# A change to a kernel

A Trainium2 kernel in Tile for eight cores. Each change is traced through the code before it is run; then its result is given, and at the end why.

## The inputs

From the reference program:

~~~python
D_MODEL = 1024
BATCH = 1
SEQ = 1024
DEPTH = 1
ATTN_WIDTH = 512
N_HEADS = 8
HEAD_DIM = 64
N_KV_GROUPS = 2
HEADS_PER_GROUP = N_HEADS // N_KV_GROUPS
KV_WIDTH = N_KV_GROUPS * HEAD_DIM
CMP_LEN = 32
CMP_STRIDE = 16
CMP_HIDDEN = 256
SEL_BLOCK = 64
SEL_TOPN = 16
WINDOW = 512
Q_BLOCK = 64
N_BRANCH = 3
ROPE_THETA = 10000.0
SSM_WIDTH = D_MODEL - ATTN_WIDTH
SSM_GROUP = 16
SSM_GROUPS = SSM_WIDTH // SSM_GROUP
SSM_STATE = 64
SSM_CHUNK = 128
DT_MIN = 1e-3
DT_MAX = 1e-1
EPS = 1e-6
IN_WIDTH = ATTN_WIDTH + 6 * KV_WIDTH + ATTN_WIDTH + N_BRANCH * N_HEADS + 2 * SSM_WIDTH
kernel_name = "hymba_nsa_s5_hybrid"
~~~

The reference program's inputs, by name, type and shape, before any split over the cores:

~~~text
x: bfloat16 [1, 1024, 1024]
c: bfloat16 [1, 1024]
w_ada: bfloat16 [1, 1024, 3072]
b_ada: bfloat16 [1, 3072]
norm_g: bfloat16 [1, 1024]
w_in: bfloat16 [1, 1024, 2840]
q_norm_g: bfloat16 [1, 64]
k_cmp_norm_g: bfloat16 [1, 64]
k_slc_norm_g: bfloat16 [1, 64]
k_win_norm_g: bfloat16 [1, 64]
cmp_pos_k: bfloat16 [1, 32, 64]
cmp_pos_v: bfloat16 [1, 32, 64]
cmp_w1_k: bfloat16 [1, 2048, 256]
cmp_w2_k: bfloat16 [1, 256, 64]
cmp_w1_v: bfloat16 [1, 2048, 256]
cmp_w2_v: bfloat16 [1, 256, 64]
ssm_a_re: bfloat16 [1, 32, 64]
ssm_a_im: bfloat16 [1, 32, 64]
ssm_log_dt: bfloat16 [1, 32]
ssm_b_re: bfloat16 [1, 32, 64, 16]
ssm_b_im: bfloat16 [1, 32, 64, 16]
ssm_c_re: bfloat16 [1, 32, 16, 64]
ssm_c_im: bfloat16 [1, 32, 16, 64]
ssm_d: bfloat16 [1, 512]
glu_w: bfloat16 [1, 512, 512]
glu_b: bfloat16 [1, 512]
w_out: bfloat16 [1, 1024, 1024]
~~~

## The kernel

This version passes the check below. Parts that the changes do not touch are left out, as marked.

~~~python
import math
import ml_dtypes
import numpy as np
import concourse.bass as bass
import concourse.tile as tile
from concourse import mybir
BF = mybir.dt.bfloat16
HF = mybir.dt.float16
F32 = mybir.dt.float32
I32 = mybir.dt.int32
A = mybir.ActivationFunctionType
ALU = mybir.AluOpType
# ... lines 13 to 15 left out
TWO_PI = 6.2831850
# ... lines 17 to 31 left out
def _tables():
# ... lines 33 to 39 left out
    ident = np.eye(128)
# ... lines 41 to 46 left out
def _bc(ap, axis, shape):
    return ap.unsqueeze(axis).to_broadcast(shape)
def kernel(tc, ins, outs):
# ... lines 50 to 52 left out
    ident_t = nc.inline_tensor(ident_np, name="ident_t")
    masks_t = nc.inline_tensor(masks_np, name="masks_t")
    rope_t = nc.inline_tensor(rope_np, name="rope_t")
    pid = nc.sync.partition_id()
    V, G, S_, PE = nc.vector, nc.gpsimd, nc.scalar, nc.tensor
# ... lines 58 to 62 left out
    ):
        def T(shape, dt, name, tag=None):
            return sb.tile(shape, dt, name=name, tag=tag or name)
        def MM(shape, dt, name):
            return pp.tile(shape, dt, name=name, tag="mm", bufs=2)
        def S1(shape, dt, name):
            return pp.tile(shape, dt, name=name, tag="s1", bufs=2)
        def S2(shape, dt, name):
            return pp.tile(shape, dt, name=name, tag="s2", bufs=2)
        def OO(shape, dt, name):
            return pp.tile(shape, dt, name=name, tag="oo", bufs=2)
        modall = T([128, 8, 3], F32, "modall")
        KQ = T([128, 8, 3, 128], HF, "KQ")
# ... lines 76 to 81 left out
        coll = tc.collective(
            replica_groups=[list(range(8))],
            shared_outs=[modall[:], KQ[:], RAW[:], VG[:], UN[:], YR[:], AR[:], OG[:]],
            sems=11,
        )
        with coll as cc, tc.manual_schedule(
            engines={ET.PE, ET.Activation, ET.DVE, ET.Pool, ET.SP}
        ):
            sem = list(cc.sems)
            def a2a(i, dst, src, pat, **kw):
                cc.remote_dma_broadcast_einops(dst, src, remote_sem=sem[i], rearrange=pat, **kw)
                return cc.last_trigger
            ld = nc.sync.dma_start
            def gated(after, **kw):
# ... lines 96 to 121 stand in the diff
            ld(out=rope[:].unsqueeze(1), in_=rope_t[:].rearrange("(n r) f -> n r f", r=8)[:, bass.ds(pid, 1), :])
            g3 = T([128, 3, 64], BF, "g3")
            ld(out=g3[:, 0], in_=ins["q_norm_g"][0:1, :].to_broadcast([128, 64]))
            ld(out=g3[:, 1], in_=ins["k_slc_norm_g"][0:1, :].to_broadcast([128, 64]))
            ld(out=g3[:, 2], in_=ins["k_win_norm_g"][0:1, :].to_broadcast([128, 64]))
            win = ins["w_in"][0].rearrange("(k p) c -> p k c", p=128)
            w_qk = T([128, 8, 1024], BF, "w_qk")
# ... lines 129 to 131 left out
            bre = T([128, 2, 16], BF, "bre")
            bim = T([128, 2, 16], BF, "bim")
            cn = T([16, 2, 4, 64], BF, "cn")
# ... lines 135 to 142 stand in the diff
                ld(out=bre[:], in_=ins["ssm_b_re"][0].rearrange("(q a) p c -> (a p) q c", a=2))
                ld(out=bim[:], in_=ins["ssm_b_im"][0].rearrange("(q a) p c -> (a p) q c", a=2))
                ld(out=cn[:, 0], in_=ins["ssm_c_re"][0].rearrange("g c p -> c g p"))
                ld(out=cn[:, 1], in_=ins["ssm_c_im"][0].rearrange("g c p -> c g p"))
                for k in range(0, 8, 4):
                    ld(out=w_u[:, k:k + 4, :], in_=win[:, k:k + 4, 1792:2328])
                ld(out=w_raw[:], in_=win[:, :, 512:768])
                ld(out=masks[:], in_=masks_t[:])
                for v, nm in enumerate(("k", "v")):
                    ld(out=posn[:, v], in_=ins["cmp_pos_" + nm][0].rearrange("(h l) d -> l h d", h=2))
                for k in range(8):
                    ld(out=dcol[16 * k:16 * k + 16, :], in_=ins["ssm_d"][0].rearrange("(g c) -> c g", c=16))
                ld(out=w_z[:, 0:4, 0:512], in_=win[:, 0:4, 1280:1792])
            one = T([1, 128], BF, "one")
# ... lines 157 to 159 left out
            zrow = T([1, 264], BF, "zrow")
            V.memset(zrow[:], 0.0)
            ones16 = T([128, 128], HF, "ones16")
            V.memset(ones16[:], 1.0)
            mhalf = T([128, 16], F32, "mhalf")
# ... lines 165 to 170 left out
            KR = T([128, 2, 8, 128], HF, "KR")
# ... lines 172 to 181 left out
            def pow_rsqrt(dst, src, scale, eps, P, n, name):
                t = T([P, n], F32, "pw" + name)
                G.tensor_scalar(out=t[:], in0=src, scalar1=scale, scalar2=eps, op0=ALU.mult, op1=ALU.add)
                G.tensor_tensor(out=dst, in0=t[:], in1=mhalf[0:P, 0:n], op=ALU.pow)
            def cmul(dr, di, ar_, ai_, br_, bi_, shape, tag, eng, nbi=None):
# ... lines 187 to 193 left out
                eng.tensor_tensor(out=tc_[:], in0=ar_, in1=bi_ if nbi is None else nbi, op=ALU.mult)
                eng.tensor_tensor(out=td[:], in0=ai_, in1=br_, op=ALU.mult)
                eng.tensor_tensor(out=di, in0=tc_[:], in1=td[:], op=ALU.add if nbi is None else ALU.subtract)
            L = T([128, 2, 2, 16], F32, "L")
# ... lines 198 to 200 left out
            WB = T([128, 2, 2, 128], BF, "WB")
            TT = T([128, 4, 128], BF, "TT")
            sh5 = [128, 2, 8, 16]
# ... lines 204 to 209 stand in the diff
                nr = T([128, 2], F32, "nr")
                G.tensor_scalar(out=nr[:], in0=L[:, 0, :, 6], scalar1=-1.0, scalar2=None, op0=ALU.add)
                ni = L[:, 1, :, 6]
                t1 = T([128, 2], F32, "t1")
                t2 = T([128, 2], F32, "t2")
                den = T([128, 2], F32, "den")
                G.tensor_tensor(out=t1[:], in0=are[:], in1=are[:], op=ALU.mult)
                G.tensor_tensor(out=t2[:], in0=aim[:], in1=aim[:], op=ALU.mult)
# ... lines 218 to 223 stand in the diff
                G.tensor_tensor(out=t2[:], in0=ni, in1=aim[:], op=ALU.mult)
                G.tensor_tensor(out=t1[:], in0=t1[:], in1=t2[:], op=ALU.add)
                G.tensor_tensor(out=fr[:], in0=t1[:], in1=rden[:], op=ALU.mult)
                G.tensor_tensor(out=t1[:], in0=ni, in1=are[:], op=ALU.mult)
                G.tensor_tensor(out=t2[:], in0=nr[:], in1=aim[:], op=ALU.mult)
                G.tensor_tensor(out=t1[:], in0=t1[:], in1=t2[:], op=ALU.subtract)
                G.tensor_tensor(out=fi[:], in0=t1[:], in1=rden[:], op=ALU.mult)
                cmul(bb[:, 0], bb[:, 1], _bc(fr[:], 2, [128, 2, 16]), _bc(fi[:], 2, [128, 2, 16]), bre[:], bim[:],
                     [128, 2, 16], "bbm", G)
            def ssm_ge():
# ... lines 234 to 240 stand in the diff
            def ssm_par2():
                ps_c = MM([128, 4, 16], BF, "ps_c")
                for ri in range(2):
                    for q in range(2):
                        PE.transpose(ps_c[:, 2 * ri + q], cn[:, ri, 2 * q:2 * q + 2].rearrange("c g p -> c (g p)"),
                                     ident[0:16, 0:16])
# ... lines 247 to 253 left out
                for ri in range(2):
                    for q in range(2):
                        PE.transpose(ps_w[:, 2 * ri + q], GE[:, ri, q, 0:8].rearrange("p m c -> p (m c)"), ident[:])
                S_.activation(WB[:].rearrange("p a q f -> p (a q) f"), ps_w[:], A.Copy)
            def ssm_par3():
                ps_t = MM([128, 4, 128], F32, "ps_t")
                for q in range(2):
                    for a in range(2):
                        g = 2 * q + a
                        for j in range(8):
                            for ri in range(2):
                                PE.matmul(ps_t[:, g, 16 * j:16 * j + 16],
# ... lines 266 to 272 stand in the diff
            def ssm_cl():
                f = [T(sh5, F32, f"cl{x}", f"cm{x}") for x in "abcd"]
                Lr, Li = _bc(L[:, 0, :, 8:16], 3, sh5), _bc(L[:, 1, :, 8:16], 3, sh5)
                Cr, Ci = _bc(CC[:, 0], 2, sh5), _bc(CC[:, 1], 2, sh5)
                G.tensor_tensor(out=f[0][:], in0=Lr, in1=Cr, op=ALU.mult)
                G.tensor_tensor(out=f[1][:], in0=Li, in1=Ci, op=ALU.mult)
                G.tensor_tensor(out=f[2][:], in0=Lr, in1=CC2[:].unsqueeze(2).to_broadcast(sh5), op=ALU.mult)
# ... lines 280 to 284 left out
            ch = T([128, 8], F32, "ch")
            V.tensor_scalar(out=ch[:], in0=c8[:], scalar1=0.5, scalar2=None, op0=ALU.mult)
            cth = T([128, 8], F32, "cth")
# ... lines 288 to 293 stand in the diff
            V.tensor_tensor(out=ard[:], in0=are[:], in1=dtt[:], op=ALU.mult)
            mag = T([128, 2, 16], F32, "mag")
            V.tensor_tensor(out=mag[:], in0=_bc(ard[:], 2, [128, 2, 16]), in1=_bc(tau[:], 1, [128, 2, 16]), op=ALU.mult)
            S_.activation(mag[:], mag[:], A.Exp)
            dummy = T([128, 2], F32, "dummy")
            trn = T([128, 2], F32, "trn")
            V.scalar_tensor_tensor(out=trn[:], in0=aim[:], scalar=1.0 / (2.0 * math.pi), in1=dtt[:],
                                   op0=ALU.mult, op1=ALU.mult)
            def frac(dst, src, tmp, eng):
                eng.tensor_scalar(out=tmp, in0=src, scalar1=MAGIC, scalar2=MAGIC, op0=ALU.add, op1=ALU.subtract)
# ... lines 304 to 307 left out
            frac(f1[:], trn[:], tf1[:], V)
            an = T([128, 2, 2, 16], F32, "an")
            V.tensor_tensor(out=an[:, 1], in0=_bc(f1[:], 2, [128, 2, 16]), in1=_bc(tau[:], 1, [128, 2, 16]), op=ALU.mult)
# ... lines 311 to 343 stand in the diff
            ar = T([128, 2, 2, 128], F32, "ar")
            V.tensor_tensor(out=ar[:, 1], in0=_bc(f8[:], 2, [128, 2, 128]), in1=_bc(nn[:], 1, [128, 2, 128]), op=ALU.mult)
# ... lines 346 to 353 stand in the diff
            CG = T([128, 3, 64], F32, "CG")
            G.tensor_tensor(out=CG[:], in0=gf[:], in1=_bc(rope[:, 0:64], 1, [128, 3, 64]), op=ALU.mult)
# ... lines 356 to 362 stand in the diff
            for k in range(8):
                if k % 2:
                    S_.activation(hT[:, k], ps_x[1][:, k // 2], A.Identity, scale=s1[:, k:k + 1], bias=mod[:, k:k + 1])
# ... lines 366 to 374 stand in the diff
            ps_kv = S1([128, 512], F32, "ps_kv")
            for k in range(8):
                PE.matmul(ps_kv[:], hT[:, k], w_qk[:, k, 512:1024], start=(k == 0), stop=(k == 7))
            ps_u = MM([128, 512], F32, "ps_u")
            ps_g = MM([128, 24], F32, "ps_g")
# ... lines 380 to 386 left out
            S_.activation(sq[:].rearrange("p h d -> p (h d)"), ps_q[:], A.Square)
            sk = T([128, 4, 64], F32, "sk", "f1_")
            S_.activation(sk[:].rearrange("p (b h) d -> p b (h d)", b=2), kv4[:, :, 0], A.Square)
            S_.activation(dummy[:, 1:2], mhalf[:, 0:1], A.Exp)
            tq = T([128, 8, 64], F32, "tq", "f2")
            V.tensor_tensor(out=tq[:], in0=q3, in1=_bc(CG[:, 0], 1, [128, 8, 64]), op=ALU.mult)
# ... lines 393 to 395 left out
            pow_rsqrt(hr[:, 0:8], hs[:, 0:8], 1.0, 64e-6, 128, 8, "q")
            uq = T([128, 8, 64], F32, "uq", "f3")
            V.tensor_tensor(out=uq[:, :, 0:32], in0=q3[:, :, 32:64], in1=_bc(SG[:, 0, 0:32], 1, [128, 8, 32]), op=ALU.mult)
# ... lines 399 to 404 stand in the diff
            V.tensor_tensor(out=QB[:, :, 0], in0=q3, in1=_bc(hr[:, 0:8], 2, [128, 8, 64]), op=ALU.mult)
            for b in range(2):
                for g in range(2):
                    S_.activation(VS[:, 4 * g:4 * g + 4, 65 * b:65 * b + 64],
                                  _bc(kv4[:, b, 1, 64 * g:64 * g + 64], 1, [128, 4, 64]), A.Copy)
            gth = T([128, 24], F32, "gth")
            S_.activation(gth[:], ps_g[:], A.Tanh, scale=0.5)
            US = T([128, 8, 64], BF, "US")
            S_.activation(US[:].rearrange("p s f -> p (s f)"), ps_u[:], A.Copy)
# ... lines 414 to 458 left out
            cc.wait_inc(sem[1], 16, acquire=[KQ[:, :, 0]])
            cc.wait_inc(sem[2], 16, acquire=[KQ[64:128, :, 1:3]])
            cc.wait_inc(sem[3], 16, acquire=[UN[:]])
            cc.wait_inc(sem[4], 16, acquire=[VG[:]])
            cc.wait_inc(sem[5], 32, acquire=[RAW[:]])
# ... lines 464 to 469 left out
            for v, nm in enumerate(("k", "v")):
                ld(out=w2[:, v], in_=ins["cmp_w2_" + nm][0].rearrange("(h p) d -> p h d", p=128))
            gkc = T([64, 64], BF, "gkc")
            ld(out=gkc[:], in_=ins["k_cmp_norm_g"][0:1, :].to_broadcast([64, 64]))
            gkq = T([64, 64], F32, "gkq")
            ld(out=w_z[:, :, 512:1024], in_=win[:, :, 2328:2840])
            glub = T([1, 512], BF, "glub")
            ld(out=glub[:], in_=ins["glu_b"][:, :])
            gluw = T([128, 4, 512], BF, "gluw", "wada")
            ld(out=gluw[:], in_=ins["glu_w"][0].rearrange("(k p) c -> p k c", p=128))
            wout = T([128, 8, 1024], BF, "wout", "w_qk")
# ... lines 481 to 510 stand in the diff
                V.tensor_tensor(out=f[2][:], in0=ps_v[:, 1], in1=ROT[:, 0], op=ALU.mult)
                V.tensor_tensor(out=f[3][:], in0=ps_v[:, 0], in1=ROT[:, 1], op=ALU.mult)
                wr = T([128, 2, 128], F32, "wr")
# ... lines 514 to 537 stand in the diff
                        g = 2 * q + a
                        PE.matmul(ps_y[:, g], X[:, g], TT[:, g], start=True, stop=False)
                        for ri in range(2):
                            PE.matmul(ps_y[:, g], SB[:, ri, q], CL[:, ri, q, a].rearrange("p j c -> p (j c)"),
                                      start=False, stop=(ri == 1))
# ... lines 543 to 556 stand in the diff
                                           op0=ALU.add, op1=ALU.mult)
                a2a(6, YR[:], YS[:].rearrange("p j g c -> p j (g c)"), "R p S f -> S p R f")
                cc.wait_inc(sem[6], 16, acquire=[YR[:]])
            cmask, emask, mcmp = masks[:, 0:128], masks[:, 128:256], masks[:, 256:768]
            mx = T([128, 2, 2, 8], F32, "mx")
            HL = T([128, 2, 8, 2], HF, "HL")
            QP = T([64, 8, 128], HF, "QP")
            def relay():
# ... lines 565 to 573 stand in the diff
            def k0_of(b, qt):
                return 0 if b == 0 else max(0, qt - 4)
            def row_max(b, qt, half=0):
# ... lines 577 to 585 left out
                S = S1([128, 512], F32, f"S{b}_{qt}_{half}")
# ... lines 587 to 616 left out
            obank = {}
            def exps(b, q0, i):
                S = S2([128, 512], F32, f"T{b}{q0}_{i}")
# ... lines 620 to 636 left out
                P = rot.tile([128, 512], BF, name=f"P{b}{q0}_{i}", tag="P", bufs=4)
# ... lines 638 to 653 left out
            def combine(o, q0, gate, first, lastg):
                qs = slice(q0, q0 + 4)
                rc = rot.tile([128, 4], F32, name=f"rc{q0}{gate}", tag="rc")
                if gate == 0:
                    V.tensor_scalar(out=rc[:], in0=o[:, :, 64], scalar1=1e-30, scalar2=None, op0=ALU.max)
                    V.reciprocal(rc[:], rc[:])
                else:
                    V.reciprocal(rc[:], o[:, :, 64])
                cf = rot.tile([128, 4], F32, name=f"cf{q0}{gate}", tag="cf")
                V.tensor_tensor(out=cf[:], in0=rc[:], in1=VG[:, qs, 130 + gate], op=ALU.mult)
                dst = acc[:, qs]
                if not first:
                    t = rot.tile([128, 4, 64], F32, name=f"ot{q0}{gate}", tag="ot")
                    dst = t[:]
                V.tensor_tensor(out=dst, in0=o[:, :, 0:64], in1=_bc(cf[:], 2, [128, 4, 64]), op=ALU.mult)
# ... lines 669 to 687 stand in the diff
                V.tensor_tensor(out=hx[:], in0=ps_h[:], in1=hb[:].to_broadcast([128, 4, 64]), op=ALU.add)
                h2 = T([128, 4, 64], F32, "h2")
# ... lines 690 to 703 stand in the diff
                        PE.matmul(ps_kc[:, v], hg[:, 2 * v + h], w2[:, v, h], start=(h == 0), stop=(h == 1))
                vc = T([64, 65], BF, "vc")
                V.memset(vc[:, 64:65], 1.0)
                kq = T([64, 64], F32, "kq")
                kss = T([64, 1], F32, "kss")
# ... lines 709 to 730 stand in the diff
                sc = T([128, 8, 64], F32, "sc", "f2")
# ... lines 732 to 778 stand in the diff
                S_.activation(mT[:, 4:8], ps_mt[:], A.Copy)
            def p1_hi(b):
                return [lambda qt=qt, h=h: row_max(b, qt, h) for qt in (7, 6, 5, 4) for h in range(2)]
            def p1_lo(b):
                return [lambda qt=qt: row_max(b, qt) for qt in (3, 2, 1, 0)]
            def p2(b, q0):
                todo, prev = [], []
                def step(i):
                    new = (b, q0, i, *exps(b, q0, i))
                    if prev:
                        pv(*prev.pop())
                    prev.append(new)
                n = len(PACK[b, q0])
# ... lines 792 to 830 stand in the diff
                cb = slice(512 * b, 512 * b + 512)
                for k in range(4, 8):
# ... lines 833 to 835 left out
            ps_mt = MM([128, 4, 128], BF, "ps_mt0")
            for k in range(4):
                PE.transpose(ps_mt[:, k], MX[:, 128 * k:128 * k + 128], ident[:])
            V.tensor_copy(mT[:, 0:2], ps_mt[:, 0:2])
            S_.activation(mT[:, 2:4], ps_mt[:, 2:4], A.Copy)
            for b in range(2):
# ... lines 842 to 847 left out
                cc.remote_dma_broadcast_einops(OG[:, :, cb], fo[:, cb], remote_sem=sem[8 + b],
                                               repeat="R p f -> S p R f")
            for b in range(2):
                cb = slice(512 * b, 512 * b + 512)
                cc.wait_inc(sem[8 + b], 16, acquire=[OG[:, :, cb]])
# ... lines 853 to 856 left out
~~~

## The check

Each version is built for the chip and then run in the instruction-level simulator with its race detector on. The run must end, and the outputs must be finite and agree with the reference within bounds. A version can fail by a data race, a semaphore race, a deadlock, NaN or inf, wrong values, a read of memory that it has not written, or a refusal by the build. The simulator fills memory that was never written with NaN and refuses most reads of bytes that still belong to an earlier tile. Tile gives a tile its slot at its first write; tiles of one tag take their slots in the order in which the code first writes them, while other ready work may be reordered; a deadlock over slots is found when the kernel is built. The race detector takes semaphore waits and drains, with what follows from them, as order. Queue order serves between TensorE's matmuls and transposes, except in the row-tile case below; on another engine it does not order a compute instruction's write after an earlier compute instruction's read, whatever the distance. It also counts as data races, when nothing orders them, two engines on one PSUM bank and 32-partition quadrant, reads included; two matmuls from different row tiles of one tiling mode into one bank and quadrant; and two Pool instructions in which different Q7 cores both read or both write the same 16 partitions, the cores being counted from each operand's start partition. A wait on an engine's compute instruction covers its earlier compute instructions. Most reads of SBUF or PSUM bytes last written under another tensor's name are refused, padding included.

## Change 1, to the kernel above

~~~diff
--- before.py
+++ after.py
@@ -96,26 +96,25 @@
                 i = ld(**kw)
                 tc.add_manual_dep(i.ins, after.ins.name,
                                   mybir.DependencyInfo(mybir.DependencyClass.Sync, mybir.DependencyReason.DATA))
-            la = nc.scalar.dma_start
             c8 = T([128, 8], BF, "c8")
             ld(out=c8[:], in_=ins["c"][0].rearrange("(p k) -> p k", k=8))
             wada = T([128, 8, 384], BF, "wada")
             for k in range(0, 8, 4):
                 ld(out=wada[:, k:k + 4], in_=ins["w_ada"][0].rearrange("(p k) c -> p k c", k=8)[:, k:k + 4])
+            xo = T([128, 1024], BF, "xo")
+            ld(out=xo[:].unsqueeze(1), in_=ins["x"][0].rearrange("(n r) d -> n r d", r=8)[:, bass.ds(pid, 1), :])
             bada = T([1, 384], BF, "bada")
-            la(out=bada[:], in_=ins["b_ada"][:, :])
+            ld(out=bada[:], in_=ins["b_ada"][:, :])
+            ident = T([128, 128], BF, "ident")
+            ld(out=ident[:], in_=ident_t[:])
             ldt = T([128, 2], BF, "ldt")
             for a in range(2):
-                la(out=ldt[64 * a:64 * a + 64, :],
+                ld(out=ldt[64 * a:64 * a + 64, :],
                    in_=ins["ssm_log_dt"][0].rearrange("(q a) -> a q", a=2)[a:a + 1, :].to_broadcast([64, 2]))
             are = T([128, 2], BF, "are")
-            la(out=are[:], in_=ins["ssm_a_re"][0].rearrange("(q a) p -> (a p) q", a=2))
+            ld(out=are[:], in_=ins["ssm_a_re"][0].rearrange("(q a) p -> (a p) q", a=2))
             aim = T([128, 2], BF, "aim")
-            la(out=aim[:], in_=ins["ssm_a_im"][0].rearrange("(q a) p -> (a p) q", a=2))
-            xo = T([128, 1024], BF, "xo")
-            ld(out=xo[:].unsqueeze(1), in_=ins["x"][0].rearrange("(n r) d -> n r d", r=8)[:, bass.ds(pid, 1), :])
-            ident = T([128, 128], BF, "ident")
-            ld(out=ident[:], in_=ident_t[:])
+            ld(out=aim[:], in_=ins["ssm_a_im"][0].rearrange("(q a) p -> (a p) q", a=2))
             ng = T([128, 8], BF, "ng")
             ld(out=ng[:], in_=ins["norm_g"][0].rearrange("(k p) -> p k", p=128))
             rope = T([128, 128], F32, "rope")
@@ -135,8 +134,9 @@
             dcol = T([128, 4], BF, "dcol")
             posn = T([16, 2, 2, 64], BF, "posn")
             w_z = T([128, 8, 1024], BF, "w_z")
+            ld(out=w_qk[:, 0:2, 0:512], in_=win[:, 0:2, 0:512])
             def loads_mid(after):
-                gated(after, out=w_qk[:, 0:4, 0:512], in_=win[:, 0:4, 0:512])
+                gated(after, out=w_qk[:, 2:4, 0:512], in_=win[:, 2:4, 0:512])
                 ld(out=w_qk[:, 4:8, 0:512], in_=win[:, 4:8, 0:512])
                 for k in range(0, 8, 4):
                     ld(out=w_qk[:, k:k + 4, 512:1024], in_=win[:, k:k + 4, 768:1280])
@@ -204,6 +204,7 @@
             CC = T([128, 2, 2, 16], F32, "CC")
             CC2 = T([128, 2, 16], F32, "CC2")
             bb = T([128, 2, 2, 16], F32, "bb")
+            par = {}
             def ssm_par1():
                 for ri in range(2):
                     G.tensor_tensor(out=L[:, ri], in0=cs16[:, ri], in1=mag[:], op=ALU.mult)
@@ -218,6 +219,9 @@
                 G.tensor_tensor(out=den[:], in0=t1[:], in1=t2[:], op=ALU.add)
                 rden = T([128, 2], F32, "rden")
                 V.reciprocal(rden[:], den[:])
+                par["v"] = (nr, ni, t1, t2, rden)
+            def ssm_par1b():
+                nr, ni, t1, t2, rden = par["v"]
                 fr = T([128, 2], F32, "fr")
                 fi = T([128, 2], F32, "fi")
                 G.tensor_tensor(out=t1[:], in0=nr[:], in1=are[:], op=ALU.mult)
@@ -234,7 +238,9 @@
                 cmul(GE[:, 0, :, 0:8], GE[:, 1, :, 0:8],
                      _bc(L[:, 0, :, 0:8], 3, sh5), _bc(L[:, 1, :, 0:8], 3, sh5),
                      _bc(bb[:, 0], 2, sh5), _bc(bb[:, 1], 2, sh5), sh5, "ge", V)
+            SB = T([128, 2, 2, 128], BF, "SB")
             def ssm_zero():
+                G.memset(SB[:, :, :, 0:1], 0.0)
                 G.memset(CT[:].rearrange("p i q a c -> p (i q a c)"), 0.0)
                 G.memset(CL[:].rearrange("p i q a j c -> p (i q a j c)"), 0.0)
                 G.memset(GE[:].rearrange("p a q m c -> p (a q) (m c)")[:, :, 128:240], 0.0)
@@ -266,7 +272,7 @@
                                           GE[:, ri, q, 7 - j:15 - j].rearrange("p m c -> p (m c)"),
                                           CT[:, 2 * ri, q, a], start=(ri == 0), stop=(ri == 1))
                 dcf = T([128, 4], F32, "dcf")
-                G.tensor_copy(dcf[:], dcol[:])
+                V.tensor_copy(dcf[:], dcol[:])
                 for g in range(4):
                     V.scalar_tensor_tensor(out=TT[:, g], in0=ident[:], scalar=dcf[:, g:g + 1], in1=ps_t[:, g],
                                            op0=ALU.mult, op1=ALU.add)
@@ -288,6 +294,33 @@
             S_.activation(cth[:], c8[:], A.Tanh, scale=0.5)
             cs = T([128, 8], BF, "cs")
             V.scalar_tensor_tensor(out=cs[:], in0=cth[:], scalar=1.0, in1=ch[:], op0=ALU.add, op1=ALU.mult)
+            V.memset(KR[0:2], -16.0)
+            ps_m = MM([128, 3], F32, "ps_m")
+            PE.matmul(ps_m[:], zrow[:, 0:128], zrow[:, 0:3], start=True, stop=False)
+            for k in range(8):
+                for j in range(3):
+                    PE.matmul(ps_m[:, j:j + 1], wada[:, k, 128 * j:128 * j + 128], cs[:, k:k + 1],
+                              start=False, stop=False)
+            for j in range(3):
+                PE.matmul(ps_m[:, j:j + 1], bada[0:1, 128 * j:128 * j + 128], one[0:1, 0:1], start=False, stop=(j == 2))
+            mod3 = T([128, 3], F32, "mod3")
+            mcopy = V.tensor_copy(mod3[:], ps_m[:])
+            loads_mid(mcopy)
+            cc.remote_dma_broadcast_einops(modall[:], mod3[:], remote_sem=sem[0], repeat="R p f -> S p R f")
+            cc.wait_inc(sem[0], 16, acquire=[modall[:]])
+            mod = modall[:].rearrange("p r j -> p (r j)")
+            id16 = T([128, 128], HF, "id16")
+            V.tensor_copy(id16[:], ident[:])
+            xsq = T([128, 1024], BF, "xsq")
+            ss = T([128, 1], F32, "ss")
+            S_.activation(xsq[:], xo[:], A.Square, accum_out=ss[:])
+            rx = T([128, 1], F32, "rx")
+            pow_rsqrt(rx[:], ss[:], 1.0 / 1024, 1e-6, 128, 1, "x")
+            xn = T([128, 1024], HF, "xn")
+            V.tensor_scalar(out=xn[:], in0=xo[:], scalar1=rx[:], scalar2=None, op0=ALU.mult)
+            ps_x = [S2([128, 4, 128], HF, f"ps_x{i}") for i in range(2)]
+            for k in range(8):
+                PE.transpose(ps_x[k % 2][:, k // 2], xn[:, 128 * k:128 * k + 128], id16[:])
             dtt = T([128, 2], F32, "dtt")
             S_.activation(dtt[:], ldt[:], A.Exp)
             ard = T([128, 2], F32, "ard")
@@ -311,33 +344,6 @@
             V.tensor_scalar(out=an[:, 0], in0=an[:, 1], scalar1=0.25, scalar2=None, op0=ALU.add)
             tan = T([128, 2, 2, 16], F32, "tan")
             frac(an[:], an[:], tan[:], V)
-            ps_m = MM([128, 3], F32, "ps_m")
-            PE.matmul(ps_m[:], zrow[:, 0:128], zrow[:, 0:3], start=True, stop=False)
-            for j in range(3):
-                PE.matmul(ps_m[:, j:j + 1], bada[0:1, 128 * j:128 * j + 128], one[0:1, 0:1], start=False, stop=False)
-            for k in range(8):
-                for j in range(3):
-                    PE.matmul(ps_m[:, j:j + 1], wada[:, k, 128 * j:128 * j + 128], cs[:, k:k + 1],
-                              start=False, stop=(k == 7 and j == 2))
-            mod3 = T([128, 3], F32, "mod3")
-            mcopy = V.tensor_copy(mod3[:], ps_m[:])
-            loads_mid(mcopy)
-            cc.remote_dma_broadcast_einops(modall[:], mod3[:], remote_sem=sem[0], repeat="R p f -> S p R f")
-            cc.wait_inc(sem[0], 16, acquire=[modall[:]])
-            mod = modall[:].rearrange("p r j -> p (r j)")
-            id16 = T([128, 128], HF, "id16")
-            V.tensor_copy(id16[:], ident[:])
-            xsq = T([128, 1024], BF, "xsq")
-            ss = T([128, 1], F32, "ss")
-            S_.activation(dummy[:, 0:1], mhalf[:, 0:1], A.Sin)
-            S_.activation(xsq[:], xo[:], A.Square, accum_out=ss[:])
-            rx = T([128, 1], F32, "rx")
-            pow_rsqrt(rx[:], ss[:], 1.0 / 1024, 1e-6, 128, 1, "x")
-            xn = T([128, 1024], HF, "xn")
-            V.tensor_scalar(out=xn[:], in0=xo[:], scalar1=rx[:], scalar2=None, op0=ALU.mult)
-            ps_x = [S2([128, 4, 128], HF, f"ps_x{i}") for i in range(2)]
-            for k in range(8):
-                PE.transpose(ps_x[k % 2][:, k // 2], xn[:, 128 * k:128 * k + 128], id16[:])
             f8 = T([128, 2], F32, "f8")
             V.tensor_scalar(out=f8[:], in0=f1[:], scalar1=8.0, scalar2=None, op0=ALU.mult)
             frac(f8[:], f8[:], tf1[:], V)
@@ -346,8 +352,6 @@
             V.tensor_scalar(out=ar[:, 0], in0=ar[:, 1], scalar1=0.25, scalar2=None, op0=ALU.add)
             tar = T([128, 2, 2, 128], F32, "tar", "f5")
             frac(ar[:], ar[:], tar[:], V)
-            cs16 = T([128, 2, 2, 16], F32, "cs16")
-            S_.activation(cs16[:], an[:], A.Sin, scale=TWO_PI)
             gf = T([128, 3, 64], F32, "gf")
             G.tensor_copy(gf[:, 0], g3[:, 0])
             G.tensor_scalar(out=gf[:, 1:3], in0=g3[:, 1:3], scalar1=8.0, scalar2=None, op0=ALU.mult)
@@ -356,7 +360,6 @@
             SG = T([128, 3, 64], F32, "SG")
             G.tensor_tensor(out=SG[:, :, 0:32], in0=gf[:, :, 32:64], in1=_bc(rope[:, 64:96], 1, [128, 3, 32]), op=ALU.mult)
             G.tensor_tensor(out=SG[:, :, 32:64], in0=gf[:, :, 0:32], in1=_bc(rope[:, 96:128], 1, [128, 3, 32]), op=ALU.mult)
-            ssm_par1()
             s1 = T([128, 8], F32, "s1")
             V.scalar_tensor_tensor(out=s1[:], in0=mod[:, 8:16], scalar=1.0, in1=ng[:], op0=ALU.add, op1=ALU.mult)
             hT = T([128, 8, 128], HF, "hT")
@@ -366,9 +369,11 @@
                 else:
                     V.tensor_scalar(out=hT[:, k], in0=ps_x[0][:, k // 2], scalar1=s1[:, k:k + 1],
                                     scalar2=mod[:, k:k + 1], op0=ALU.mult, op1=ALU.add)
+            cs16 = T([128, 2, 2, 16], F32, "cs16")
+            S_.activation(cs16[:], an[:], A.Sin, scale=TWO_PI)
             ROT = T([128, 2, 2, 128], F32, "ROT")
             S_.activation(ROT[:], ar[:], A.Sin, scale=TWO_PI)
-            V.memset(KR[0:2], -16.0)
+            ssm_par1()
             ps_q = S1([128, 512], F32, "ps_q")
             for k in (0, 2, 1, 4, 3, 6, 5, 7):
                 PE.matmul(ps_q[:], hT[:, k], w_qk[:, k, 0:512], start=(k == 0), stop=(k == 7))
@@ -399,6 +404,7 @@
             V.tensor_tensor(out=uq[:, :, 32:64], in0=q3[:, :, 0:32], in1=_bc(SG[:, 0, 32:64], 1, [128, 8, 32]), op=ALU.mult)
             V.reduce_sum(hs[:, 8:12], sk[:], axis=AX.X)
             pow_rsqrt(hr[:, 8:12], hs[:, 8:12], 1.0, 64e-6, 128, 4, "k")
+            ssm_par1b()
             V.tensor_tensor(out=tq[:], in0=tq[:], in1=uq[:], op=ALU.add)
             QB = T([128, 8, 2, 64], HF, "QB")
             V.tensor_tensor(out=QB[:, :, 1], in0=tq[:], in1=_bc(hr[:, 0:8], 2, [128, 8, 64]), op=ALU.mult)
@@ -481,30 +487,35 @@
             for k in (4, 0):
                 ld(out=wout[:, k:k + 4], in_=ins["w_out"][0].rearrange("(k p) c -> p k c", p=128)[:, k:k + 4])
             zg = T([128, 1024], BF, "zg")
-            def z_half(b):
+            def z_chain(b):
                 cb = slice(512 * b, 512 * b + 512)
                 ps_z = MM([128, 512], F32, f"ps_z{b}")
                 for k in range(8):
                     PE.matmul(ps_z[:], hT[:, k], w_z[:, k, cb], start=(k == 0), stop=(k == 7))
+                    if k % 2:
+                        yield
                 zt = T([128, 512], F32, f"zt{b}", "f2")
                 S_.activation(zt[:], ps_z[:], A.Tanh, scale=0.5)
+                yield
                 V.scalar_tensor_tensor(out=zg[:, cb], in0=zt[:], scalar=1.0, in1=ps_z[:], op0=ALU.add, op1=ALU.mult)
             X = T([128, 4, 128], BF, "X")
-            SB = T([128, 2, 2, 128], BF, "SB")
             YS = T([128, 8, 4, 16], BF, "YS")
-            def ssm_in():
+            def ssm_chain():
                 UG = T([128, 4, 8, 16], BF, "UG")
                 V.tensor_copy(UG[:], UN[:].rearrange("p r (g c) -> p g r c", c=16))
                 ps_X = MM([128, 4, 128], BF, "ps_X")
                 for g in range(4):
                     PE.transpose(ps_X[:, g], UG[:, g].rearrange("p r c -> p (r c)"), ident[:])
                 S_.activation(X[:], ps_X[:], A.Copy)
+                yield
+                yield
                 ps_v = MM([128, 2, 2, 128], F32, "ps_v")
                 for ri in range(2):
                     for q in range(2):
                         for a in range(2):
                             PE.matmul(ps_v[64 * a:64 * a + 64, ri, q], WB[:, ri, q, 64 * a:64 * a + 64],
                                       X[:, 2 * q + a], start=True, stop=True)
+                yield
                 f = [T([128, 2, 128], F32, f"v{i}") for i in range(4)]
                 V.tensor_tensor(out=f[0][:], in0=ps_v[:, 0], in1=ROT[:, 0], op=ALU.mult)
                 V.tensor_tensor(out=f[1][:], in0=ps_v[:, 1], in1=ROT[:, 1], op=ALU.mult)
@@ -514,24 +525,26 @@
                 wi = T([128, 2, 128], F32, "wi")
                 G.tensor_tensor(out=wr[:], in0=f[0][:], in1=f[1][:], op=ALU.add)
                 G.tensor_tensor(out=wi[:], in0=f[2][:], in1=f[3][:], op=ALU.subtract)
-                return wr, wi
-            def ssm_scan(wr, wi):
+                yield
+                ssm_par3()
+                yield
                 zr = T([128, 2, 128], F32, "zr")
                 zi = T([128, 2, 128], F32, "zi")
-                for q in range(2):
-                    rho = mag[:, q, 15:16].to_broadcast([128, 128])
-                    V.tensor_tensor_scan(out=zr[:, q], data0=rho, data1=wr[:, q], initial=0.0, op0=ALU.mult, op1=ALU.add)
-                    V.tensor_tensor_scan(out=zi[:, q], data0=rho, data1=wi[:, q], initial=0.0, op0=ALU.mult, op1=ALU.add)
-                G.memset(SB[:, :, :, 0:1], 0.0)
-                za, zb, zc, zd = (T([128, 2, 128], F32, f"z{i}", f"v{i}") for i in range(4))
-                G.tensor_tensor(out=za[:], in0=zr[:], in1=ROT[:, 0], op=ALU.mult)
+                for z, w in ((zr, wr), (zi, wi)):
+                    for q in range(2):
+                        rho = mag[:, q, 15:16].to_broadcast([128, 128])
+                        V.tensor_tensor_scan(out=z[:, q], data0=rho, data1=w[:, q], initial=0.0,
+                                             op0=ALU.mult, op1=ALU.add)
+                    if z is zr:
+                        za, zb, zc, zd = (T([128, 2, 128], F32, f"z{i}", f"v{i}") for i in range(4))
+                        G.tensor_tensor(out=za[:], in0=zr[:], in1=ROT[:, 0], op=ALU.mult)
+                        G.tensor_tensor(out=zc[:], in0=zr[:], in1=ROT[:, 1], op=ALU.mult)
                 V.tensor_tensor(out=zb[:], in0=zi[:], in1=ROT[:, 1], op=ALU.mult)
-                G.tensor_tensor(out=zc[:], in0=zr[:], in1=ROT[:, 1], op=ALU.mult)
                 V.tensor_tensor(out=zd[:], in0=zi[:], in1=ROT[:, 0], op=ALU.mult)
                 G.tensor_tensor(out=SB[:, 0, :, 1:128], in0=za[:, :, 0:127], in1=zb[:, :, 0:127], op=ALU.subtract)
                 G.tensor_tensor(out=SB[:, 1, :, 1:128], in0=zc[:, :, 0:127], in1=zd[:, :, 0:127], op=ALU.add)
-            yst = {}
-            def ssm_y1():
+                for _ in range(4):
+                    yield
                 ps_y = MM([128, 4, 128], F32, "ps_y")
                 for q in range(2):
                     for a in range(2):
@@ -543,14 +556,14 @@
                 yf = T([128, 512], F32, "yf", "f0")
                 S_.activation(yf[:], ps_y[:].rearrange("p g f -> p (g f)"), A.Copy)
                 y2 = T([128, 512], F32, "y2", "f3")
-                G.tensor_tensor(out=y2[:], in0=yf[:], in1=yf[:], op=ALU.mult)
+                S_.activation(y2[:], ps_y[:].rearrange("p g f -> p (g f)"), A.Square)
                 G.tensor_scalar(out=y2[:], in0=y2[:], scalar1=GELU_B, scalar2=1.0, op0=ALU.mult, op1=ALU.add)
                 G.tensor_tensor(out=y2[:], in0=y2[:], in1=yf[:], op=ALU.mult)
-                yst["yf"], yst["y2"] = yf, y2
-            def ssm_y2():
-                yf, y2 = yst["yf"], yst["y2"]
+                for _ in range(5):
+                    yield
                 yt = T([128, 512], F32, "yt", "f4")
                 S_.activation(yt[:], y2[:], A.Tanh, scale=GELU_A)
+                yield
                 for g in range(4):
                     V.scalar_tensor_tensor(out=YS[:, :, g], in0=yt[:, 128 * g:128 * g + 128].rearrange("p (j c) -> p j c", c=16),
                                            scalar=1.0, in1=yf[:, 128 * g:128 * g + 128].rearrange("p (j c) -> p j c", c=16),
@@ -565,9 +578,8 @@
                 for b in (1, 0):
                     V.tensor_copy(QX[b][64:128].rearrange("p q (r n) -> p q r n", n=16),
                                   KQ[64:128, :, 0].rearrange("p r (q n) -> p q r n", n=16))
-                for b in (1, 0):
-                    S_.activation(KR[64:128, b].rearrange("p e (r n) -> p e r n", n=16),
-                                  KQ[64:128, :, 1 + b].rearrange("p r (e n) -> p e r n", n=16), A.Copy)
+                    V.tensor_copy(KR[64:128, b].rearrange("p e (r n) -> p e r n", n=16),
+                                  KQ[64:128, :, 1 + b].rearrange("p r (e n) -> p e r n", n=16))
             def relay_p():
                 G.tensor_copy(QP[:].rearrange("p q (r n) -> p q r n", n=16),
                               KQ[0:64, :, 0].rearrange("p r (q n) -> p q r n", n=16))
@@ -669,19 +681,21 @@
                 if not first:
                     V.tensor_tensor(out=AS[:, qs] if lastg else acc[:, qs], in0=acc[:, qs], in1=dst, op=ALU.add)
             cst = {}
-            def cmp_hidden():
+            def cmp_chain():
                 ps_p = MM([128, 2, 16], BF, "ps_p")
                 for v in range(2):
                     for h in range(2):
                         PE.transpose(ps_p[64 * h:64 * h + 64, v], posn[:, v, h], ident[0:16, 0:16])
                 for v in range(2):
                     V.tensor_copy(RAW[:, v, :, 126:128], ps_p[:, v].rearrange("p (a r) -> p r a", a=2))
+                yield
                 ps_h = MM([128, 4, 64], F32, "ps_h")
                 for v in range(2):
                     for h in range(2):
                         for l in range(16):
                             PE.matmul(ps_h[:, 2 * v + h], w1[:, v, l, 128 * h:128 * h + 128],
                                       RAW[:, v, l % 8, l // 8:128:2], start=(l == 0), stop=(l == 15))
+                        yield
                 hb = T([128, 4, 1], F32, "hb")
                 V.tensor_copy(hb[:], ps_h[:, :, 63:64])
                 hx = T([128, 4, 64], F32, "hx")
@@ -690,14 +704,15 @@
                 G.tensor_tensor(out=h2[:], in0=hx[:], in1=hx[:], op=ALU.mult)
                 G.tensor_scalar(out=h2[:], in0=h2[:], scalar1=GELU_B, scalar2=1.0, op0=ALU.mult, op1=ALU.add)
                 G.tensor_tensor(out=h2[:], in0=h2[:], in1=hx[:], op=ALU.mult)
-                cst["hx"], cst["h2"] = hx, h2
-            def cmp_out():
-                hx, h2 = cst["hx"], cst["h2"]
                 G.tensor_tensor(out=gkq[:], in0=gkc[:], in1=g3[0:64, 0], op=ALU.mult)
+                for _ in range(4):
+                    yield
                 ht = T([128, 4, 64], F32, "ht")
                 S_.activation(ht[:], h2[:], A.Tanh, scale=GELU_A)
+                yield
                 hg = T([128, 4, 64], HF, "hg")
                 V.scalar_tensor_tensor(out=hg[:], in0=ht[:], scalar=1.0, in1=hx[:], op0=ALU.add, op1=ALU.mult)
+                yield
                 ps_kc = MM([64, 2, 64], F32, "ps_kc")
                 for v in range(2):
                     for h in range(2):
@@ -709,22 +724,25 @@
                 S_.activation(kq[:], ps_kc[:, 0], A.Square, scale=0.5, accum_out=kss[:])
                 krs = T([64, 1], F32, "krs")
                 pow_rsqrt(krs[:], kss[:], 1.0 / 64, 1e-6, 64, 1, "c")
+                yield
                 V.tensor_scalar(out=vc[:, 0:64], in0=ps_kc[:, 1], scalar1=0.5, scalar2=None, op0=ALU.mult)
+                yield
+                yield
                 kcn = T([64, 64], F32, "kcn")
                 V.tensor_scalar(out=kcn[:], in0=ps_kc[:, 0], scalar1=krs[:], scalar2=0.5, op0=ALU.mult, op1=ALU.mult)
                 kcb = T([64, 64], HF, "kcb")
                 V.tensor_tensor(out=kcb[:], in0=kcn[:], in1=gkq[:], op=ALU.mult)
+                yield
                 ps_ct = MM([64, 64], HF, "ps_ct")
                 PE.transpose(ps_ct[:], kcb[:], id16[0:64, 0:64])
                 kcT = T([64, 64], HF, "kcT")
                 V.tensor_copy(kcT[:], ps_ct[:])
-                cst["vc"], cst["kcT"] = vc, kcT
-            def cmp_soft():
-                kcT = cst["kcT"]
+                yield
                 ps_s = MM([128, 8, 64], F32, "ps_s")
                 PE.matmul(ps_s[:].rearrange("p q n -> p (q n)"), ident[:], mcmp, start=True, stop=False)
                 for qt in range(8):
                     PE.matmul(ps_s[:, qt], QP[:, qt], kcT[:], start=False, stop=(qt == 7))
+                yield
                 nmc = T([128, 8], F32, "nmc")
                 V.tensor_reduce(out=nmc[:], in_=ps_s[:], axis=AX.X, op=ALU.max, negate=True)
                 V.tensor_scalar(out=nmc[:], in0=nmc[:], scalar1=1.0e29, scalar2=None, op0=ALU.min)
@@ -732,47 +750,54 @@
                 V.tensor_tensor(out=sc[:], in0=ps_s[:], in1=_bc(nmc[:], 2, [128, 8, 64]), op=ALU.add)
                 pc = T([128, 8, 64], BF, "pc")
                 S_.activation(pc[:], sc[:], A.Exp)
+                yield
+                yield
                 ps_pt = MM([64, 8, 128], BF, "ps_pt")
                 for qt in range(8):
                     PE.transpose(ps_pt[:, qt], pc[:, qt], ident[:])
                 pct = T([64, 8, 128], BF, "pct")
                 S_.activation(pct[:], ps_pt[:], A.Copy)
-                cst["pct"] = pct
-            def cmp_pv(q0):
-                pct, vc = cst["pct"], cst["vc"]
-                o = MM([128, 4, 65], F32, f"oc{q0}")
-                for i in range(4):
-                    PE.matmul(o[:, i], pct[:, q0 + i], vc[:], start=True, stop=True)
-                combine(o, q0, 0, False, False)
+                yield
+                yield
+                for q0 in (4, 0):
+                    o = MM([128, 4, 65], F32, f"oc{q0}")
+                    for i in range(4):
+                        PE.matmul(o[:, i], pct[:, q0 + i], vc[:], start=True, stop=True)
+                    combine(o, q0, 0, False, False)
+                    yield
             gb = T([128, 1024], F32, "gb", "SRC")
             def gate_rows():
                 for b in range(2):
-                    ps_gb = MM([128, 4, 128], F32, f"ps_gb{b}")
-                    for k in range(4):
-                        dg = rot.tile([128, 128], HF, name=f"dg{b}{k}", tag="dg")
-                        G.tensor_scalar(out=dg[:], in0=id16[:], scalar1=mod[:, 16 + 4 * b + k:17 + 4 * b + k],
-                                        scalar2=None, op0=ALU.mult)
-                        PE.matmul(ps_gb[:, k], ones16[:], dg[:], start=True, stop=True)
-                    S_.activation(gb[:, 512 * b:512 * b + 512], ps_gb[:].rearrange("p k f -> p (k f)"), A.Copy)
+                    dg = T([128, 4, 128], HF, f"dg{b}", f"f{b}_")
+                    G.tensor_tensor(out=dg[:], in0=_bc(id16[:], 1, [128, 4, 128]),
+                                    in1=_bc(mod[:, 16 + 4 * b:20 + 4 * b], 2, [128, 4, 128]), op=ALU.mult)
+                    ps_gb = MM([128, 512], F32, f"ps_gb{b}")
+                    PE.matmul(ps_gb[:], ones16[:], dg[:].rearrange("p k f -> p (k f)"), start=True, stop=True)
+                    S_.activation(gb[:, 512 * b:512 * b + 512], ps_gb[:], A.Copy)
             MX = T([128, 1024], BF, "MX", "xsq")
             mT = T([128, 8, 128], BF, "mT")
-            def glu():
+            def glu_chain():
                 y_own = YR[:].rearrange("p r f -> p (r f)")
                 ps_yt = MM([128, 4, 128], BF, "ps_yt")
                 for k in range(4):
                     PE.transpose(ps_yt[:, k], y_own[:, 128 * k:128 * k + 128], ident[:])
                 yT = T([128, 4, 128], BF, "yT")
                 S_.activation(yT[:], ps_yt[:], A.Copy)
+                yield
+                yield
                 ps_gl = MM([128, 512], F32, "ps_gl")
                 for k in range(4):
                     PE.matmul(ps_gl[:], yT[:, k], gluw[:, k], start=(k == 0), stop=False)
                 PE.matmul(ps_gl[:], two[:], glub[:], start=False, stop=True)
                 sg = T([128, 512], F32, "sg", "f3")
                 S_.activation(sg[:], ps_gl[:], A.Tanh, scale=0.25)
+                yield
+                yield
                 sy = T([128, 512], F32, "sy", "f4")
                 V.scalar_tensor_tensor(out=sy[:], in0=sg[:], scalar=1.0, in1=y_own, op0=ALU.add, op1=ALU.mult)
                 V.scalar_tensor_tensor(out=MX[:, 512:1024], in0=sy[:], scalar=0.125, in1=zg[:, 512:1024],
                                        op0=ALU.mult, op1=ALU.mult)
+                yield
                 ps_mt = MM([128, 4, 128], BF, "ps_mt1")
                 for k in range(4):
                     PE.transpose(ps_mt[:, k], MX[:, 512 + 128 * k:640 + 128 * k], ident[:])
@@ -792,39 +817,43 @@
                 todo = [lambda i=i: step(i) for i in range(n)]
                 todo.append(lambda: pv(*prev.pop()))
                 return todo
-            def weave(*lists):
+            def weave(side, rate, *lists):
                 items = sorted(((i + 0.5) / len(l), j, i) for j, l in enumerate(lists) for i in range(len(l)))
                 for _, j, i in items:
                     lists[j][i]()
+                    for _ in range(rate):
+                        next(side, None)
+            def side_work():
+                yield from ssm_chain()
+                yield from z_chain(0)
+                yield from cmp_chain()
+                yield from z_chain(1)
+                yield from glu_chain()
+            side = side_work()
             ssm_zero()
             ssm_ge()
+            gate_rows()
             ssm_par2()
             ssm_cl()
             relay()
-            weave(p1_lo(1))
-            ssm_par3()
+            relay_p()
+            weave(side, 1, p1_lo(1))
             rows(1, 0)
-            wr_wi = ssm_in()
-            weave(p1_hi(0), p2(1, 0), [lambda: None, lambda: ssm_scan(*wr_wi)])
+            weave(side, 1, p1_hi(0), p2(1, 0))
             rows(0, 4)
             combine(obank[1, 0], 0, 2, True, False)
-            ssm_y1()
-            relay_p()
-            weave(p1_hi(1) + p1_lo(0), p2(0, 4), [lambda: None, ssm_y2, cmp_hidden])
+            weave(side, 1, p1_hi(1), p2(0, 4))
             rows(1, 4)
+            combine(obank[0, 4], 4, 1, True, False)
+            weave(side, 2, p1_lo(0), p2(1, 4))
             rows(0, 0)
-            combine(obank[0, 4], 4, 1, True, False)
-            weave(p2(1, 4), [cmp_out, lambda: z_half(0)])
-            weave(p2(0, 0), [cmp_soft])
-            gate_rows()
-            cmp_pv(0)
-            cmp_pv(4)
+            weave(side, 2, p2(0, 0))
+            for _ in side:
+                pass
             combine(obank[1, 4], 4, 2, False, True)
             combine(obank[0, 0], 0, 1, False, True)
-            z_half(1)
             a2a(7, AR[:], AS[:], "R (S n) q d -> S (q n) R d", sizes={"n": 16})
             cc.wait_inc(sem[7], 16, acquire=[AR[:]])
-            glu()
             ps_o = [S1([128, 512], F32, f"ps_o{b}") for b in range(2)]
             fo = T([128, 1024], BF, "fo", "xn")
             for b in range(2):
~~~

### Trace

1. The hunks, in order.
 - Loads: the `la` queue goes; `bada`, `ldt`, `are`, `aim` use `ld`; `xo` and `ident` come earlier.
 - `w_qk[:, 0:2, 0:512]` is loaded ungated; `loads_mid` now gates `2:4`.
 - Loads aside, `ssm_par1` splits at `rden`; `par["v"]` carries `nr, ni, t1, t2, rden` to `ssm_par1b`.
 - `SB` and its column-0 memset move to `ssm_zero`; `dcf` goes from Pool to DVE.
 - The `ps_m`, `mod3`, `sem[0]`, `xn`, `ps_x` block moves ahead of `dtt`, with the bias matmuls last; the KR memset joins it; one dummy Sin goes.
 - `cs16`, `ROT`, `ssm_par1` come after `hT`; `ssm_par1b` comes after the `pow_rsqrt` of `hr[:, 8:12]`.
 - z, ssm, cmp and glu become generators on tag "mm" and tags f0, f2, f3, f4, v0 to v3.
 - `y2` is squared by ACT from `ps_y`; the KR relay goes to DVE.
 - `gate_rows` uses `dg` of tag `f{b}_` and one 512-column matmul, and runs early.
 - `weave` takes `side` and `rate`; the main order changes.

2. Could the SP queue block itself? `loads_mid(mcopy)` makes the first gated DMA wait for `mod3`. That needs `wada`, `bada` and `c8`, all issued by `ld` above it, and the first `w_qk` piece is above it too. The pieces `0:2`, `2:4`, `4:8` cover k = 0 to 7 once. Nothing behind the gate feeds `ps_m`.

3. `ps_m` accumulation. The zero matmul with `start=True` writes all three columns; 24 matmuls and three bias matmuls follow with `start=False`, and the last has `stop=(j == 2)`. The Trainium skill's PSUM page says a matmul without the first flag adds where the bit is set; the zero matmul set the bits on all three columns. The order of summands is all that changes. `one` and `zrow` are created above.

4. The moved front, engine by engine. ACT runs `cth`, Square of `xo`, then `dtt`, `mag`; DVE runs `cs`, KR, `mcopy`, `id16`, `xn`, then `ard`. `xn` waits on Pool `rx`, which waits on ACT Square, which waits only on `xo`. PE runs `ps_m`, then the transposes. Each wait points at an earlier line, so there is no cycle. `ps_x` takes two tiles of S2, which has two slots, and `hT` reads both. `mod` is first read in `s1`, after `cc.wait_inc(sem[0], 16, ...)`; each core sends `mod3` before that wait.

5. Is `cs16` written before `ssm_par1` reads it? The Sin now stands after the `hT` loop, and `ssm_par1()` after `ROT`. Its `V.reciprocal(rden)` waits for Pool `den`, which needs `L` and so ACT Sin; ACT reaches Sin after the odd `hT`, which needs `s1` from earlier DVE work. That closes. `ssm_par1b` unpacks `nr, ni, t1, t2, rden` in the order stored, and runs long before `ssm_ge` reads `bb`. Removing the dummy Sin drops a write to `dummy[:, 0:1]`; no printed line reads that column.

6. `SB` column 0. `ssm_zero()` runs before the first `weave`, and `SB[:, ri, q, 1:128]` is written in `ssm_chain`. The `ps_y` matmuls read 128 columns, all covered. `TT` comes from `ssm_par3()`, inside the chain before `ps_y`.

7. The scan loop. First trip z = `zr`, w = `wr`: two DVE scans, then `za` and `zc` are created with v0 and v2. Those slots held `f[0]` and `f[2]`, whose last readers are the Pool ops writing `wr` and `wi`, earlier lines. Second trip fills `zi`; then `zb`, `zd` on v1 and v3. No tile of these tags is read after its replacement.

8. Now the generator count. ssm yields 2, 1, 1, 1, 4, 5, 1 = 15. z(0) yields 4 + 1 = 5, to 20. cmp: posn 1 (21), `ps_h` 4 (25), then 4 (29), `ht` 30, `hg` 31, `krs` 32, `vc` two (34), `kcb` 35, `kcT` 36, `ps_s` 37, `pc` two (39), `pct` two (41), `oc4` 42, `oc0` 43. z(1) ends at 48; glu adds 5, to 53.

9. Do the cmp combines fall after `acc` is first written? `combine(o, q0, 0, False, False)` for q0 = 4 runs on call 42. Before `combine(obank[0, 4], 4, 1, True, False)` there are 4 calls, then 8 + n + 1, then 8 + n + 1. `PACK` is left out. By `k0_of`, with four 128-column pieces per [128, 512] tile, branch 1 at q0 = 0 has 10 pieces (n = 3) and branch 0 at q0 = 4 has 5+6+7+8 = 26 (n = 7). That gives 4 + 12 + 16 = 32, below 42. `acc[:, 0:4]` is written after the second weave, about call 16. The next weave has about 10 items at rate 2 and reaches 52, so calls 42 and 43 land there, after both first writes. The final `combine(..., True)` calls follow the `for _ in side` drain, and `next(side, None)` tolerates an exhausted generator.

10. Main-chain order. `rows(0, 4)` follows `p1_hi(0)`; `rows(1, 4)` follows `p1_hi(1)`; `rows(0, 0)` follows `p1_lo(0)`, now in the fourth weave. OO has two slots: `[1, 0]` is combined before `[1, 4]` is opened, and `[0, 4]` before `[0, 0]`. No third tile is needed at once.

11. Tag "mm", two slots, with tiles open across yields. About call 16, z(0) has written two matmuls of `ps_z0` when `rows(0, 4)` runs; about call 32, `ps_kc` is open at `rows(1, 4)`. At 52 `ps_gl` has been read by `sg`. Within the chain, `ps_ct` comes after `kcn`, the last read of `ps_kc`. The body of `rows` is left out; one "mm" tile in it still fits beside the open one, while two that must alternate slots would not be ruled out. The printed lines show no such pair.

12. f2: `tq`, `zt0`, `sc`, `zt1` follow one another because the chains are sequential. In the printed lines, f3: `uq`, `y2`, `sg`; f4: `yt`, `sy`; `y2` is read by `yt` well before `sg`. `gb` of tag SRC is written earlier now; its slot waits for the earlier tile's sends, which are triggered above. No printed line after it takes SRC.

13. `gate_rows` values. `dg[p, k, f] = id16[p, f] * mod[p, 16+4b+k]`; for b = 1, `mod[:, 20:24]` ends at column 24 of 24. Flattened, the product with `ones16` gives one value per column, 512 fp32, exactly one bank. The operands are SBUF on Pool, and both matmul operands are HF.

14. Engines and banks. `y2` is now ACT reading PSUM, legal, on the same engine as `yf`. The Pool relay covers partitions 0 to 63 and the new Pool ops start at partition 0, so core numbering agrees. KR rows 64 to 127 come from KQ at the same partitions on DVE, after the `sem[2]` wait. `ps_kc` is read by ACT and then DVE in one bank; Tile serialises a same-bank pair of two engines.

15. Weighing. `sem[6]` is sent and awaited once in code order, before glu. The riskiest new access is the accumulation into `acc[:, 4:8]` from the side chain, closed by `combine(obank[0, 4], 4, 1, True, False)` standing before call 42. The residual doubt is slot pressure on "mm" around the unseen `rows`, which would be a deadlock. The forecast is a pass.

Verdict before the run: it passes the check (chance of passing: 77 in 100).

### Result

The version passed the check.

## Why change 1 passed

A near version read memory that it had not written, or went out of bounds:

~~~text
concourse.bass_interp.WorkerFailure: Worker process crashed during simulation: 2 (exit code 1), 3 (exit code 1), 4 (exit code 1), 5 (exit code 1), 7 (exit code 1), 8 (exit code 1)
Worker 2 raised RuntimeError: Attempt to read data for sbuf tensor SB_517 (id: 122) accessed memory that's partially uninitialized
(The other workers' errors are in this exception's `raised`, and on stderr.)
~~~

From that version to this one:

~~~diff
--- before.py
+++ after.py
@@ -239,5 +239,7 @@
                      _bc(L[:, 0, :, 0:8], 3, sh5), _bc(L[:, 1, :, 0:8], 3, sh5),
                      _bc(bb[:, 0], 2, sh5), _bc(bb[:, 1], 2, sh5), sh5, "ge", V)
+            SB = T([128, 2, 2, 128], BF, "SB")
             def ssm_zero():
+                G.memset(SB[:, :, :, 0:1], 0.0)
                 G.memset(CT[:].rearrange("p i q a c -> p (i q a c)"), 0.0)
                 G.memset(CL[:].rearrange("p i q a j c -> p (i q a j c)"), 0.0)
@@ -498,5 +500,4 @@
                 V.scalar_tensor_tensor(out=zg[:, cb], in0=zt[:], scalar=1.0, in1=ps_z[:], op0=ALU.add, op1=ALU.mult)
             X = T([128, 4, 128], BF, "X")
-            SB = T([128, 2, 2, 128], BF, "SB")
             YS = T([128, 8, 4, 16], BF, "YS")
             def ssm_chain():
~~~

Column 0 of `SB` is the easiest place to break. `ssm_chain` writes only `SB[:, 0, :, 1:128]` and `SB[:, 1, :, 1:128]`, yet the `ps_y` matmuls take `SB[:, ri, q]`, all 128 columns. The scan rewrite drops the kernel's earlier `G.memset(SB[:, :, :, 0:1], 0.0)`, which stood in `ssm_scan`. The version stays right because `ssm_zero` now begins with that same memset, and `ssm_zero()` is called before the first `weave`, so before `side` ever runs `ssm_chain`. The tile is created above `ssm_zero`, and all writes and reads go through that one `SB`.

The near version has no such memset and creates `SB` beside `X`. Its run stopped with `sbuf tensor SB_517 ... accessed memory that's partially uninitialized`. The message does not name the reading instruction. The first full-width read in the printed code is the `ps_y` matmul with `SB[:, ri, q]`, so that is likely the one refused: 127 of 128 columns written, one not.

The rule is the check's: a matmul's read of memory never written is refused, and one missing column suffices. Moving the tile's creation up does not supply the value; the memset line does.

On a chip. No chip run of this version is shown, and a pass in the simulator leaves that open.

The trace in hindsight. The forecast was right. Step 6 decided it: it set the `1:128` writes and the `ssm_zero()` call against the 128-column read, with the memset itself noted in step 1. Recounted: 15, 20, 43, 48 and 53 yields; 24 plus 3 matmuls in step 3; columns 20 to 24 in step 13. One clause of step 5 is false: `den` does not need `L`, because it adds the squares of `are` and `aim`. It only stands behind the `L` ops in Pool's code order, and those read `cs16`, so the step's conclusion that nothing closes a cycle still holds. The weave lengths in step 9 (n = 3 and 7, total 32) and the later 52 are derived from `k0_of` because `PACK` is left out. Step 11 rests on the unseen body of `rows`, and step 10 on unseen use of `OO`. The pass settles the "mm" slot doubt of steps 11 and 15: the build found no deadlock. Step 15 ranked `acc` as riskiest, whereas the near run shows `SB` column 0 was the nearer danger.

To carry over. When a rewrite moves a loop into a new function and drops a small memset, compare the columns written with the columns a later full-width read takes, and find the line, called earlier, that fills the remainder.
